# A change to a kernel

A Trainium2 kernel in Tile. Each change is traced through the code before it is run; then its result is given, and at the end why.

## The inputs

From the reference program:

~~~python
D_MODEL = 1024
BATCH = 1
SEQ = 1024
DEPTH = 2
CTX_LEN = 256
GRID_W = 64
BLOCK = 128
WINDOW = 128
ROPE_BASE = 10000.0
NORM_EPS = 1e-6
NEG_INF = -1e30
F32 = jnp.float32
MIX_W = D_MODEL
RW_HEAD = 64
RW_W = MIX_W // 4
RW_HEADS = RW_W // RW_HEAD
RW_DECAY_LORA = 32
RW_ICLR_LORA = 32
RW_GATE_LORA = 64
RW_GN_EPS = 64e-5
DF_W = MIX_W // 4
DF_HEADS = 4
DF_V = DF_W // DF_HEADS
DF_QK = DF_V // 2
GQ_W = MIX_W - RW_W - DF_W
GQ_HEAD = 64
GQ_HEADS = GQ_W // GQ_HEAD
GQ_KV = 2
GQ_GROUP = GQ_HEADS // GQ_KV
D_FF = ((8 * D_MODEL // 3 + 127) // 128) * 128
IN_SIZES = (RW_W, RW_W, RW_W, RW_GATE_LORA, 2 * RW_DECAY_LORA, 2 * RW_ICLR_LORA,
            DF_HEADS * 2 * DF_QK, DF_HEADS * 2 * DF_QK, DF_W,
            GQ_HEADS * GQ_HEAD, GQ_KV * GQ_HEAD, GQ_KV * GQ_HEAD)
IN_W = sum(IN_SIZES)
kernel_name = 'hybrid_rwkv7_diffattn_swa_prefix_dit'
_first_inputs = setup_inputs
_narrow_inputs = setup_inputs
~~~

The reference program's inputs, by name, type and shape:

~~~text
x: float32 [1, 1024, 1024]
c: float32 [1, 1024]
ctx: float32 [1, 256, 1024]
c_ctx: float32 [1024]
ada_w: float32 [2, 1024, 6144]
ada_b: float32 [2, 6144]
norm_g: float32 [2, 4, 1024]
w_in: float32 [2, 1024, 2496]
w_out: float32 [2, 1024, 1024]
rw_conv: float32 [2, 3, 768]
rw_w0: float32 [2, 2, 256]
rw_w_up: float32 [2, 2, 32, 256]
rw_a0: float32 [2, 2, 256]
rw_a_up: float32 [2, 2, 32, 256]
rw_g_up: float32 [2, 64, 256]
rw_k_k: float32 [2, 256]
rw_k_a: float32 [2, 256]
rw_r_k: float32 [2, 4, 64]
rw_ln_g: float32 [2, 256]
rw_ln_b: float32 [2, 256]
df_lambda: float32 [2, 4, 32]
df_norm_g: float32 [2, 64]
gq_sink: float32 [2, 8]
ff_w_gate: float32 [2, 1024, 2816]
ff_w_up: float32 [2, 1024, 2816]
ff_w_down: float32 [2, 2816, 1024]
ff_conv_w: float32 [2, 3, 2816]
ff_conv_b: float32 [2, 2816]
~~~

## The kernel

This version passes the check below. Parts that the changes do not touch are left out, as marked.

~~~python
import math
from contextlib import ExitStack
import numpy as np
import concourse.bass as bass
import concourse.tile as tile
from concourse import mybir
from concourse._compat import with_exitstack
F32 = mybir.dt.float32
F32R = mybir.dt.float32r
BF16 = mybir.dt.bfloat16
I32 = mybir.dt.int32
AF = mybir.ActivationFunctionType
ALU = mybir.AluOpType
AX = mybir.AxisListType
PSUM = bass.MemoryType.PSUM
DRAM = bass.MemoryType.DRAM
D = 1024
T = 1280
NT = 10
NCTX = 2
KD = 8
DFF = 2816
NF = DFF // 128
NEPS = 1e-6
GEPS = 64e-5
CDEC = -0.5 * math.exp(-0.5)
NEG = -1e30
SEGS = ((0, 256), (256, 1024))
DEPTH = 2
IB = 1
QR = 'sync'
QA = 'sync'
QN = 'sync'
QI = 'gpsimd'
SA = (6, 4)
SB = (7, 7)
LAG = 2
VT = ((), (1,3))
YB = 2
QB = 1
PKB = 12
SHARE = 1.0
AHD = (0.3, 0.3)
AHG = (0.05, 0.05)
LEAD = (2, 2)
GQL = (2, 2)
ADS = (4, 4)
HPG = (0, 0)
HPA = (0, 0)
ABF = 8
NLO = "vp"
QF = "sync"
OPX = (1, 3, 5, 7)
VHB = 1
QSB = 3
PTB = 3
GPB = 4
TL = True
BASE = ("hA0", "fB", "x", "xj", "h")
DLD = (1, 1)
OPB = 1, 3, 3
ED = "p"
EX = "v"
EY = "v"
EZ = "p"
ES = "p"
EM = "v"
# ... lines 68 to 71 left out
HB = 2
MRB = "od"
UFB = "ds"
ODB = 1
XB = 2
RRB = 2
PCP = ()
GRAM = 2
ADB = 0
HPO = (4000, 1000)
INV = ('pvp', 'vpp')
RSP = ""
GXB = 2
GDL = (4, 4)
GHI = "v"
GLO = "p"
RT = "x", "x", "dr", "dh", "dl"
NX = 2
FA = 2
RB = 3
UB = 2
DF_HEADS = 4
DF_SCALE = 32 ** -0.5
LN2 = math.log(2.0)
GQ_SCALE = 64 ** -0.5
# ... lines 97 to 113 left out
    same = (t[:, None] // 64) == (t[None, :] // 64)
# ... lines 115 to 136 left out
    for nm, dim in (("df", 32), ("gq", 64)):
# ... lines 138 to 147 left out
class K:
    def __init__(self, ctx, tc, a, out, stop=None):
        self.ctx, self.tc, self.nc, self.a, self.out = ctx, tc, tc.nc, a, out
        self.stop = stop
        ec = ctx.enter_context
        self.cp = ec(tc.tile_pool(name="const", bufs=1))
        self.dp = ec(tc.tile_pool(name="dram", bufs=1, space=DRAM))
        self.sp = ec(tc.tile_pool(name="small", bufs=1))
        self.uid = 0
        self.rs = None
        self.banks, self.pools, self.mp = {}, {}, None
    def nm(self, p):
        self.uid += 1
        return f"{p}{self.uid}"
    def sbuf(self, name, tags=(), side="left"):
        es = ExitStack()
        p = es.enter_context(self.tc.tile_pool(name=name, bufs=1, reuse_waits="tile", side=side))
        for t in tags:
            self.pools[t] = p
            es.callback(self.pools.pop, t)
        if not tags:
            self.mp = p
        return es
    def psum(self, name, banks, side="left"):
        es = ExitStack()
        self.pp = p = es.enter_context(self.tc.tile_pool(name=name, bufs=1, space=PSUM, reuse_waits="tile", side=side))
        for n, (t, k) in banks.items():
            self.banks[n] = (p, t, k)
            es.callback(self.banks.pop, n, None)
        return es
    def al(self, tag, shape, bufs=1, dt=F32, n=None):
        return self.pools.get(tag, self.mp).tile(shape, dt, tag=tag, bufs=bufs, name=self.nm(n or tag))
    def sm(self, shape, tag, bufs=2, dt=F32):
        return self.sp.tile(shape, dt, tag=tag, bufs=bufs, name=self.nm(tag))
    def bk(self, n):
        pool, tag, bufs = self.banks[n if n in self.banks else None]
        return pool.tile([128, 512], F32, tag=tag, bufs=bufs, name=self.nm(n))
    def dram(self, shape, n):
        return self.dp.tile(shape, F32, name=n, tag=n)
    def load(self, out, in_, q=None):
        (q or self.nc.sync).dma_start(out=out, in_=in_)
    def rsqrt(self, y, ss, scale, eps, n, op1=ALU.add, tag="n"):
        v = self.nc.vector
        p = ss.shape[0]
# ... lines 192 to 198 left out
        for _ in range(3):
# ... lines 200 to 208 left out
    def split(self, hi, lo, src, eh, el):
        nc = self.nc
        if eh == "a":
            nc.scalar.activation(hi, src, AF.Copy)
        elif eh == "v":
            nc.vector.tensor_copy(hi, src)
        else:
            nc.gpsimd.tensor_copy(hi, src)
        e = nc.vector if el == "v" else nc.gpsimd
        e.tensor_tensor(out=lo, in0=src, in1=hi, op=ALU.subtract)
    def mm3(self, out, lh, ll, rh, rl, first, last):
        mm = self.nc.tensor.matmul
        mm(out, lh, rh, start=first, stop=False)
        mm(out, lh, rl, start=False, stop=False)
        mm(out, ll, rh, start=False, stop=last)
    def consts(self):
        nc, a = self.nc, self.a
        self.ident = self.cp.tile([128, 128], F32, name="ident", tag="ident")
# ... lines 227 to 238 left out
        self.scr_n = self.dram([3, 128 * 1024], "scr_n")
# ... lines 240 to 243 left out
        nc.scalar.activation(t, r, AF.Tanh, scale=0.5)
        nc.vector.tensor_scalar(out=t, in0=t, scalar1=1.0, scalar2=0.5, op0=ALU.add, op1=ALU.mult)
        nc.vector.tensor_tensor(out=t, in0=t, in1=r, op=ALU.mult)
        ps = self.bk("c")
        nc.tensor.transpose(ps[:, :16], t, self.ident[:16, :16])
        self.sT = self.cp.tile([128, 8, 2], F32, name="sT", tag="sT")
# ... lines 250 to 278 left out
    def ada_first(self):
# ... lines 280 to 304 left out
        A = self.sm([128, 2, 8], "modA", 2)
# ... lines 306 to 308 left out
    def modT(self, l, part):
# ... lines 310 to 315 left out
        ps = self.bk("modT")
# ... lines 317 to 319 left out
        A = self.sm([128, 2, 8], "modA", 2)
# ... lines 321 to 335 left out
        ps = self.bk("par")
# ... lines 337 to 359 left out
    def rw_consts2(self, l):
        nc, a = self.nc, self.a
        c = lambda n, sh, dt=F32: self.al(n, sh, 1, dt)
        self.Rb = [c(f"R{j}", [128, 4, 128]) for j in range(2)]
        for t in self.Rb:
            nc.gpsimd.memset(t, 0.0)
        self.lnp = c("lnp", [128, 2, 256])
        self.load(self.lnp[:, 0], a["rw_ln_g"][l].partition_broadcast(128))
        self.load(self.lnp[:, 1], a["rw_ln_b"][l].partition_broadcast(128))
        self.gup = c("gup", [64, 256])
        self.load(self.gup, a["rw_g_up"][l])
# ... lines 371 to 390 left out
    def mask(self, tag, r):
        m = self.al(tag, [128, 4])
        self.load(m[r:r + 8], self.a["k_mask8"])
        return m
    def gq_consts(self):
        self.mask8 = self.mask("mask8", 64)
        self.identr = self.al("identr", [128, 128], 1, F32R)
        self.nc.vector.tensor_copy(self.identr, self.ident)
        self.band3 = None
    def xsrc(self, i, t):
        if i < 0:
            if t < NCTX:
                return self.a["ctx"][0, t * 128:(t + 1) * 128, :]
            return self.a["x"][0, (t - NCTX) * 128:(t - NCTX + 1) * 128, :]
        return self.scr_x[i][t * 128:(t + 1) * 128, :]
    def norm_hT(self, *args, **kw):
        K.together(self.norm_steps(*args, **kw))
    def norm_rows(self, src, tiles):
# ... lines 409 to 426 left out
        return xs
    def norm_steps(self, src, tiles, A, SH, dst, one=None, hb=HB):
        nc = self.nc
        n = len(tiles)
# ... lines 431 to 443 left out
    GROUPS = (((2, 3, 4), (0, 1)), ((5, 6, 7), (8, 9)))
    def load_hT(self, *args):
        h = []
        K.together(self.load_steps(h, *args))
        return h
    def load_steps(self, h, src, g, half, A, SH):
        tiles = self.GROUPS[g][half]
        n = 128 * len(tiles)
        w = n
        h += [self.al("hB" if half else f"hA{g}", [128, 2, w], 8, F32R) for _ in range(KD)]
        yield from self.norm_steps(src, tiles, A, SH, lambda k: (h[k][:, 0], h[k][:, 1]))
    def wchunk(self, l, cols):
        out = []
        w2 = lambda k: (self.al("wr", [128, 512], 3), self.al("w", [128, 512], 22, F32R, "wh"),
                        self.al("w", [128, 512], 22, F32R, "wl"))
        K.together(self.wsteps(out, l, cols, w2))
        return out
    def wsteps(self, out, l, cols, slots):
        for k in range(KD):
            r, hi, lo = slots(k)
            w = 0
            for c0, n in cols:
                self.load(r[:, w:w + n], self.a["w_in"][l, k * 128:(k + 1) * 128, c0:c0 + n])
                w += n
            self.split(hi[:, :w], lo[:, :w], r[:, :w], "a", "v" if k % 2 else "p")
            out.append((hi, lo))
            yield
    def fm_proj(self, W, o, m, evac, g, halves):
        for i in halves:
            t0, n = self.GROUPS[g][i][0] * 128, len(self.GROUPS[g][i]) * 128
            ps = self.bk("fm")
            for k in range(KD):
                (wh, wl), h = W[k], self.h[i][k]
                self.mm3(ps[:m, :n], wh[:, o:o + m], wl[:, o:o + m], h[:, 0], h[:, 1], k == 0, k == KD - 1)
            evac(ps[:m, :n], slice(t0, t0 + n))
    def rw_proj(self, W, o, j, g, halves):
        def evac(ps, tok):
            st = self.al("stg", [128, 384], 4)[:, :tok.stop - tok.start]
            self.nc.scalar.activation(st, ps, AF.Copy)
            self.load(self.scr_raw[j][:, tok], st)
        self.fm_proj(W, o, 128, evac, g, halves)
    def rw_lora(self, W, o_gd, o_wd, g, halves):
        nc = self.nc
        def egd(ps, tok):
            st = self.al("stg", [128, 384], 4)[:64, :tok.stop - tok.start]
            nc.scalar.activation(st, ps, AF.Tanh, scale=0.5)
            nc.gpsimd.tensor_scalar(out=st, in0=st, scalar1=1.0, scalar2=0.5, op0=ALU.add, op1=ALU.mult)
            self.load(self.scr_sg[:, tok], st)
        def ewa(ps, tok):
            st = self.al("stg", [128, 384], 4)[:, :tok.stop - tok.start]
            nc.scalar.activation(st[0:64], ps[0:64], AF.Tanh)
            nc.vector.tensor_copy(st[64:128], ps[64:128])
            self.load(self.scr_wa[:, tok], st)
        self.fm_proj(W, o_wd, 128, ewa, g, (1, 0))
        self.fm_proj(W, o_gd, 64, egd, g, halves)
    def tm_proj(self, W, i, j, w):
        ps = self.bk("tm")
        c = slice(j * 128, j * 128 + 128)
        for k in range(KD):
            self.mm3(ps[:, :w], self.h[i][k][:, 0, c], self.h[i][k][:, 1, c], W[k][0][:, :w], W[k][1][:, :w], k == 0, k == KD - 1)
        return ps
    def rope(self, dst, ps, tab, g, dim):
        nc = self.nc
        hf = dim // 4
# ... lines 508 to 519 left out
        nc.gpsimd.tensor_tensor(out=dst, in0=t1[:, :w], in1=t2[:, :w], op=ALU.add)
    def parts(self, x, src, n, w, d, scale=1.0):
        nc = self.nc
        xv = x[:, :2 * w].rearrange("p (n s d) -> p n s d", n=n, s=2)
        sv = src.rearrange("p (n d) -> p n d", n=n)
        if scale != 1.0:
            nc.vector.tensor_scalar(out=sv, in0=sv, scalar1=scale, scalar2=None, op0=ALU.mult)
        nc.scalar.activation(xv[:, :, 0], sv, AF.Copy)
        nc.gpsimd.tensor_tensor(out=xv[:, :, 1], in0=sv, in1=xv[:, :, 0], op=ALU.subtract)
# ... lines 529 to 542 left out
    ATTN = ((0, [(960, 512)]), (512, [(1472, 256), (2240, 256)]), (1024, [(1728, 512)]))
    def attn_proj(self, l, g, W0=None, done=None):
# ... lines 545 to 547 left out
        for base, cols in self.ATTN:
            W = W0 if W0 and base == 0 else self.wchunk(l, cols)
            for i, j, t in [(i, j, t) for i in range(2) for j, t in enumerate(self.GROUPS[g][i])]:
# ... lines 551 to 564 left out
                elif base == 512:
                    nc.scalar.activation(o, ps, AF.Copy)
                    if not ctx:
                        self.rope(o[:, 256:384], ps[:, 256:384], self.rope_gq[:, t - NCTX], 2, 64)
# ... lines 569 to 571 left out
                else:
                    if ctx:
                        nc.scalar.activation(o, ps, AF.Copy)
                    else:
                        self.rope(o, ps, self.rope_gq[:, t - NCTX], 8, 64)
                    self.parts(x, o, 8, 512, 64)
                def store(base=base, t=t, x=x, tok=tok):
                    if base == 0:
                        st = self.stacks(x, 8).rearrange("p (a h) t -> p a h t", a=2)
                        for i in range(2):
                            for m in range(2):
                                dst = self.scr_df[i, :, m, :, tok].rearrange("h p t -> p h t")
                                self.load(dst[32 - 32 * i:96 - 32 * i], st[64 * m:64 * m + 64, i])
                                self.load(dst[64 * i:64 * i + 32], st[64 * m:64 * m + 32, i])
                    elif base == 512:
                        st = self.stacks(x[:, 0:256], 2)
                        dst = self.scr_gk[:, :, tok].rearrange("g p t -> p g t")
                        self.load(dst[0:64], st[0:64, 0:2])
                        self.load(dst[64:192], st[:, 0:2])
                    else:
                        self.load(self.scr_gq[t], self.stacks(x, 8))
# ... lines 593 to 599 left out
    def in_rwkv(self, l, g):
        last = l == DEPTH - 1
        hv = (0,) if last and g == 0 else (1, 0)
        W = self.wchunk(l, [(512, 448)])
        self.rw_lora(W, 256, 320, g, hv)
        self.rw_proj(W, 0, 4, g, (1, 0))
        self.rw_proj(W, 128, 5, g, (1, 0))
        W = self.wchunk(l, [(0, 512)])
        for j, h in ((0, hv), (2, (1, 0)), (1, hv), (3, (1, 0))):
            self.rw_proj(W, j * 128, j, g, h)
    def in_start(self, l, src):
        self.mod = self.modT(l, 0) if l else self.ada_first()
        self.h = [[]]
        self.W0 = []
        yield from self.load_steps(self.h[0], src, 0, 0, *self.mod)
    def in_weights(self, l):
        pair = []
        def slots(k):
            hi = self.al("fB", [128, 512], 8, F32R)
            if k > 5:
                lo = self.al("fraw", [128, 512], 2, F32R)
            else:
                if k % 2 == 0:
                    pair[:] = [self.al("fwh", [128, 2, 512], 3, F32R)]
                lo = pair[0][:, k % 2]
            return self.al("cv", [128, 512], 2), hi, lo
        yield from self.wsteps(self.W0, l, self.ATTN[0][1], slots)
    def in_first(self, l, src, done):
        A, SH = self.mod
# ... lines 629 to 637 left out
        for _ in self.attn_proj(l, 0, self.W0, done):
            for _ in range(4):
                next(side, None)
    def in_second(self, l, src):
        nxt = [self.load_hT(src, 1, 0, *self.mod)]
        self.in_rwkv(l, 0)
        self.h = nxt + [self.load_hT(src, 1, 1, *self.mod)]
        self.in_rwkv(l, 1)
    BATCH = ((0, 1, 2, 3), (4, 5, 6, 7, 16, 17, 18, 19), (8, 9, 10, 11, 12, 13, 14, 15))
    def rw_conv(self, ct, pr, v, last, x):
        nc = self.nc
        a = 256 * pr
        raw = self.al("raw" + x, [128, 3, 258], 1)
        j0 = 1 if last and pr == 0 else 0
        lo, hi = (a if pr < 2 else a - 1), (a + 256 if pr in (0, 4) else a + 257)
        if pr < 2:
            nc.gpsimd.memset(raw[:, :, 0:1], 0.0)
        if pr in (0, 4):
            nc.gpsimd.memset(raw[:, :, 257:258], 0.0)
        self.load(raw[:, j0:, lo - a + 1:hi - a + 1],
                  self.scr_raw[2 * j0 + ct:6:2, :, lo:hi].rearrange("j p t -> p j t"), getattr(nc, QR))
        res = []
        for i in range(3):
# ... lines 661 to 665 left out
            w = [self.pt[:, 6 * t + 2 * i + ct:6 * t + 2 * i + ct + 1] for t in range(3)]
            nc.scalar.activation(o, raw[:, i, 1:257], AF.Copy, scale=w[1])
            for t in (0, 2):
                nc.vector.scalar_tensor_tensor(out=o, in0=raw[:, i, t:t + 256], scalar=w[t], in1=o, op0=ALU.mult, op1=ALU.add)
        return res[0], res[1]
    def rw_begin(self):
        two = lambda: [[[None] * 5 for _ in range(2)] for _ in range(2)]
        return dict(v=[self.al("rv", [128, T], 2) for _ in range(2)], pq=two(), kb=two(), R=None,
                    G=[None] * 20, wa={},
                    wc=self.sm([128, 20, 2, 2], "wc", 1),
                    bon=[self.sm([128, 20], "bonus", 2) for _ in range(2)])
    def rw_prep(self, st, ct, pr, last, x=""):
        nc = self.nc
        v, wc = st["v"][ct], st["wc"]
        vv, gp, act, mm = nc.vector, nc.gpsimd, nc.scalar, nc.tensor.matmul
        pt, ph = self.pt, self.ph
        kkw, rkw = pt[:, 22 + ct:23 + ct], pt[:, 26 + ct:27 + ct]
        tmp = lambda sh, n, dt=F32: self.al("rt" + x, sh, self.RTB, dt, n)
        tm1 = lambda sh, n, dt=F32: self.al("r1" + x, sh, 3 if x else 4, dt, n)
        w0c = self.w0b.rearrange("p (d c) -> p d c", d=2)[:, :, ct * 128:ct * 128 + 128]
        w2c = self.lora[0:64].rearrange("p (d c) -> p d c", d=2)[:, :, ct * 128:ct * 128 + 128]
        c0 = pr * 256
        sl = slice(c0, c0 + 256)
        r, k = self.rw_conv(ct, pr, v, last, x)
        if ct == 0:
            st["wa"][pr] = self.al("wa", [128, 256], 2)
            self.load(st["wa"][pr], self.scr_wa[:, sl], getattr(nc, QR))
        wa = st["wa"][pr]
        sq = tm1([128, 256], "sq")
        act.activation(sq, k, AF.Square, scale=kkw)
        pk = self.bk("kn")
        for i in range(2):
# ... lines 698 to 704 left out
        vv.tensor_tensor(out=th, in0=pw.rearrange("p (i d c) -> p i d c", i=2, d=2),
                         in1=w0c.unsqueeze(1).broadcast_to([128, 2, 2, 128]), op=ALU.add)
        act.activation(th, th, AF.Tanh, scale=0.5)
        yield
        thh = tmp([128, 2, 2, 128], "thh", F32R)
        act.activation(thh, th, AF.Copy, bias=1.0)
        thl = tmp([128, 2, 2, 128], "thl", F32R)
        vv.scalar_tensor_tensor(out=thl, in0=th, scalar=1.0, in1=thh, op0=ALU.add, op1=ALU.subtract)
        rx = tm1([128, 4, 64], "rx")
        act.activation(rx, rs.unsqueeze(2).broadcast_to([128, 4, 64]), AF.Copy)
        ps = self.bk("kk")
        for i in range(2):
            nc.tensor.transpose(ps[:, i * 128:i * 128 + 128], rx[:, 2 * i:2 * i + 2].rearrange("p a b -> p (a b)"), self.ident)
        kk = tm1([128, 256], "kk")
        vv.scalar_tensor_tensor(out=kk, in0=k, scalar=kkw, in1=ps[:, :256], op0=ALU.mult, op1=ALU.mult)
# ... lines 720 to 722 left out
        for d in range(2):
            mm(pa[:, d * 256:d * 256 + 256], self.lora[64:128, d * 256 + ct * 128:d * 256 + ct * 128 + 128], wa[64:128],
               start=True, stop=True)
            act.activation(ta[:, d], pa[:, d * 256:d * 256 + 256], AF.Tanh, scale=0.5,
                           bias=ph[:, 2 * d + ct:2 * d + ct + 1])
        kb2 = k.unsqueeze(1).broadcast_to([128, 2, 256])
        kd = tmp([128, 2, 256], "kd")
        act.activation(kd, ta, AF.Identity, scale=ph[:, 4 + ct:5 + ct], bias=ph[:, 6 + ct:7 + ct])
        vv.tensor_tensor(out=kd, in0=kd, in1=kb2, op=ALU.mult)
        vv.scalar_tensor_tensor(out=ta, in0=ta, scalar=1.0, in1=kk.unsqueeze(1).broadcast_to([128, 2, 256]),
                                op0=ALU.add, op1=ALU.mult)
        yield
        for d in range(2):
# ... lines 736 to 740 left out
            ea = tmp([128, 512], "ea")
            act.activation(ea, pc, AF.Exp, scale=CDEC)
            eb = tm1([128, 256], "eb")
            act.activation(eb, pc[:, 0:256], AF.Exp, scale=-CDEC)
            if (pr, d) in ((1, 1), (4, 0)):
                slot = ("pkC", 2) if (pr, ct) == (1, 0) else ("pkD", 6)
            else:
                slot = ("pkA", 10) if pr in (0, 2) or (pr, ct) == (1, 0) else ("pkB", PKB)
            pq = self.al(slot[0], [128, 4, 128], slot[1], n="pq")
            kb = self.al(slot[0], [128, 4, 128], slot[1], n="kb")
            s0 = 4 * pr if d == 0 else (0 if pr == 0 else 20 - 4 * pr)
            if d == 0:
                f = lambda ap: ap.rearrange("p (c t) -> p c t", c=4)
                fq = f
                gp.tensor_copy(wc[:, s0:s0 + 4, ct, 0], ea[:, 63:256:64])
            else:
                f = lambda ap: ap[:, ::-1].rearrange("p (c t) -> p c t", c=4)
                fq = lambda ap: ap.rearrange("p (c t) -> p c t", c=4)[:, ::-1, :]
                gp.tensor_copy(wc[:, s0:s0 + 4, ct, 1], ea[:, 0:256:64][:, ::-1])
            gp.tensor_tensor(out=pq[:, :, 64:128], in0=f(kk), in1=f(ea[:, 256:512]), op=ALU.mult)
            vv.tensor_tensor(out=kb[:, :, 0:64], in0=f(kd[:, d]), in1=f(eb), op=ALU.mult)
            vv.tensor_tensor(out=kb[:, :, 64:128], in0=f(ta[:, d]), in1=f(eb), op=ALU.mult)
            gp.tensor_tensor(out=pq[:, :, 0:64], in0=fq(r), in1=fq(ea[:, 0:256]), op=ALU.mult)
            pi = pr if d == 0 else 4 - pr
            st["pq"][ct][d][pi], st["kb"][ct][d][pi] = pq, kb
            yield
        bs = tm1([128, 256], "bs")
        gp.tensor_tensor(out=bs, in0=kd[:, 0], in1=kd[:, 1], op=ALU.add)
        vv.scalar_tensor_tensor(out=bs, in0=bs, scalar=rkw, in1=r, op0=ALU.mult, op1=ALU.mult)
        bon = self.bk("bon")
        for i in range(2):
            mm(bon[:, 2 * i:2 * i + 2], bs[:, i * 128:i * 128 + 128], self.cols[:, 0:2], start=True, stop=True)
        vv.tensor_copy(st["bon"][ct][:, 4 * pr:4 * pr + 4], bon[:, :4])
        yield
    @staticmethod
    def chunk(d, s):
        return s if d == 0 else (16 + s if s < 4 else s - 4)
    def rw_system(self, st, ct, b, p0):
        nc = self.nc
        nv = self.scr_n[b].rearrange("(s u z i j) -> s z i u j", u=8, z=2, i=32, j=32)
        dst = self.scr_n[b].rearrange("(s d c h z i j) -> c h z i (s d) j", d=2, c=2, h=2, z=2, i=32, j=32)
        for h in range(2):
            ps = self.bk("sys")
            hp = slice(64 * h, 64 * h + 64)
            for i in range(4):
                for d in range(2):
                    c = self.chunk(d, self.BATCH[b][p0 + i])
                    x = (2 * i + d) * 64
                    nc.tensor.matmul(ps[64:128, x:x + 64], st["kb"][ct][d][c // 4][hp, c % 4, 64:128],
                                     st["pq"][ct][d][c // 4][hp, c % 4, 64:128], start=True, stop=True)
            o = self.al("rt", [128, 8, 64], self.RTB, n="nm")
            nc.scalar.activation(o[64:128], ps[64:128].rearrange("p (n c) -> p n c", n=8), AF.Copy, scale=-0.5)
            for z in range(2):
                self.load(dst[ct, h, z, :, 2 * p0:2 * p0 + 8], o[64 + 32 * z:96 + 32 * z, :, 32 * z:32 * z + 32], getattr(nc, QN))
        yield
    def rw_inverse(self, b):
        nc = self.nc
        vv = nc.vector if INV[self.l][b] == "v" else nc.gpsimd
        n = len(self.BATCH[b]) * 16
        N = self.al("N", [128, 32, 32])[:n]
        self.load(N, self.scr_n[b, :n * 1024].rearrange("(p i j) -> p i j", i=32, j=32), getattr(nc, QI))
        Y = self.al("Y", [128, 32, 32])[:n]
        yf = Y.rearrange("p i j -> p (i j)")
        nc.gpsimd.memset(yf, 0.0)
        nc.gpsimd.memset(yf[:, 0:1024:33], 1.0)
        tmp = self.al("invt", [128, 256])[:n]
        yield
        for j in range(31, 0, -1):
            w = 32 - j
            o = tmp[:, 0:j * w].rearrange("p (a b) -> p a b", b=w)
            vv.tensor_tensor(out=o, in0=N[:, 0:j, j].unsqueeze(2).broadcast_to([n, j, w]),
                             in1=Y[:, j, j:32].unsqueeze(1).broadcast_to([n, j, w]), op=ALU.mult)
            vv.tensor_tensor(out=Y[:, 0:j, j:32], in0=Y[:, 0:j, j:32], in1=o, op=ALU.add)
            if j % IB == 0:
                yield
        si = self.scr_i[b, :, :n * 1024]
        self.load(si[0], yf, getattr(nc, QI))
        nc.scalar.activation(N, Y.rearrange("p i j -> p j i"), AF.Copy)
        self.load(si[1], N.rearrange("p i j -> p (i j)"), getattr(nc, QI))
    def rw_gram(self, st, s):
        nc = self.nc
        mm, vv = nc.tensor.matmul, nc.vector
        b = [i for i in range(3) if s in self.BATCH[i]][0]
        p = self.BATCH[b].index(s)
        G = st["G"][s] = self.al("G", [128, 8, 128], self.GB)
        for h in range(2):
            ps = self.bk("gram")
            hp = slice(64 * h, 64 * h + 64)
            for d in range(2):
                c = self.chunk(d, s)
                for ct in range(2):
                    x = (2 * d + ct) * 128
                    mm(ps[:, x:x + 128], st["kb"][ct][d][c // 4][hp, c % 4], st["pq"][ct][d][c // 4][hp, c % 4], start=True, stop=True)
            vv.tensor_tensor(out=G[:, h:8:2].rearrange("p (d c) t -> p d c t", d=2), in0=ps.rearrange("p (d c t) -> p d c t", d=2, c=2),
                             in1=self.gmask.unsqueeze(2).broadcast_to([128, 2, 2, 128]), op=ALU.mult)
        if p % 4 == 0:
            st["XT"] = XT = self.al("XT", [128, 32, 32], self.XTB)
            self.load(XT[64:96], self.scr_i[b, 1].rearrange("(n z i j) -> z i n j", z=2, i=32, j=32)[0][:, 8 * p:8 * p + 32], nc.scalar)
        XT = st["XT"]
        ps = self.bk("off")
        m1 = XT[96:128].rearrange("p n j -> p (n j)")[:, p % 4 * 256:p % 4 * 256 + 256]
        for u in range(8):
            mm(ps[96:128, u * 32:u * 32 + 32], G[64:96, u, 96:128], XT[64:96, p % 4 * 8 + u], start=True, stop=True)
        nc.scalar.activation(m1, ps[96:128, 0:256], AF.Copy)
        iv = self.scr_i[b, 0].rearrange("(s u z i j) -> s z i u j", u=8, z=2, i=32, j=32)
        for z in range(2):
            self.load(G[64 + 32 * z:96 + 32 * z, :, 64 + 32 * z:96 + 32 * z], iv[p, z], nc.scalar)
        for u in range(8):
            mm(ps[64:96, 256 + u * 32:288 + u * 32], m1[:, u * 32:u * 32 + 32], G[96:128, u, 96:128], start=True, stop=True)
        nc.scalar.activation(G[64:96, :, 96:128], ps[64:96, 256:512].rearrange("p (u j) -> p u j", u=8), AF.Copy)
    GB, XTB, RTB = 2, 1, 6
    def rw_kv(self, st, s):
        nc = self.nc
        kv = st["kv", s] = self.al("kv", [128, 2, 512], 2)
        cs = [self.chunk(d, s) for d in range(2)]
        x = 64 * (19 - cs[1])
        if s < 19:
            dg = self.al("dg", [128, 4, 128], 1)
            nc.gpsimd.tensor_tensor(out=dg, in0=self.ident.unsqueeze(1).broadcast_to([128, 4, 128]),
                                    in1=st["wc"][:, s].rearrange("p c d -> p (c d)").unsqueeze(2).broadcast_to([128, 4, 128]), op=ALU.mult)
        for ct in range(2):
# ... lines 862 to 864 left out
            for d in range(2):
                if s < 19:
                    nc.tensor.matmul(pb[:, d * 128:d * 128 + 128], st["kb"][ct][d][cs[d] // 4][:, cs[d] % 4], dg[:, 2 * ct + d],
                                     start=True, stop=True)
                vsrc = st["v"][ct][:, 64 * cs[0]:64 * cs[0] + 64] if d == 0 else vr
                nc.tensor.transpose(pb[0:64, 256 + d * 128:384 + d * 128], vsrc, self.ident)
            if s < 19:
                nc.scalar.activation(kv[:, ct, 0:256], pb[:, 0:256], AF.Copy, scale=self.cols[:, 2:3])
            nc.scalar.activation(kv[0:64, ct, 256:512], pb[0:64, 256:512], AF.Copy)
    def rw_step(self, st, s, last):
        nc = self.nc
        mm, vv, act = nc.tensor.matmul, nc.vector, nc.scalar
        gt, kv = st["G"][s], st["kv", s]
        cs = [self.chunk(d, s) for d in range(2)]
        R = st["R"]
        wc = st["wc"][:, s].rearrange("p c d -> p (c d)")
        CD = [(ct, d, (2 * ct + d) * 128) for ct in range(2) for d in range(2)]
        if R is not None:
            if s < 19:
                Rw = self.al("Rw", [128, 4, 64], 1)
                for h in range(2):
                    hp = slice(64 * h, 64 * h + 64)
                    nc.gpsimd.tensor_tensor(out=Rw[hp], in0=R[hp, :, 64 * h:64 * h + 64],
                                            in1=wc[hp].unsqueeze(2).broadcast_to([64, 4, 64]), op=ALU.mult)
        pv = self.bk("y")
        for ct, d, x in CD:
            for h in range(2):
                mm(pv[64:128, x + 64 * h:x + 64 * h + 64], gt[0:64, 4 * d + 2 * ct + h, 64:128],
                   kv[0:64, ct, 256 + d * 128 + h * 64:320 + d * 128 + h * 64], start=True, stop=True)
        ys = self.al("ys", [128, 512], 2)
        act.activation(ys[64:128], pv[64:128], AF.Copy)
        if R is not None:
            py = self.bk("y")
            for ct, d, x in CD:
                mm(py[:, x:x + 128], st["pq"][ct][d][cs[d] // 4][:, cs[d] % 4], R[:, x // 128], start=True, stop=True)
            vv.tensor_tensor(out=ys[64:128], in0=py[64:128], in1=ys[64:128], op=ALU.add)
            act.activation(ys[0:64], py[0:64], AF.Copy)
        yield
        px = self.bk("y")
        for ct, d, x in CD:
            for h in range(2):
                mm(px[64:128, x + 64 * h:x + 64 * h + 64], gt[64:128, 4 * d + 2 * ct + h, 64:128],
                   ys[64:128, x + 64 * h:x + 64 * h + 64], start=True, stop=True)
        vv.tensor_copy(kv[64:128, :, 256:512], px[64:128].rearrange("p (c x) -> p c x", c=2))
        yield
        if s < 19:
            pr = self.bk("y")
            for ct, d, x in CD:
                mm(pr[:, x:x + 128], kv[:, ct, d * 128:d * 128 + 128], kv[:, ct, 256 + d * 128:384 + d * 128], start=True, stop=True)
            Rn = st["R"] = self.Rb[s % len(self.Rb)]
            for h in range(2):
                hp = slice(64 * h, 64 * h + 64)
                o, i = Rn[hp, :, 64 * h:64 * h + 64], pr[hp].rearrange("p (n v) -> p n v", n=4)[:, :, 64 * h:64 * h + 64]
                if R is None:
                    vv.tensor_copy(o, i)
                else:
                    vv.tensor_tensor(out=o, in0=i, in1=Rw[hp], op=ALU.add)
            yield
        if last and s < 4:
            return
        po = self.bk("y")
        for ct, d, x in CD:
            for h in range(2):
                mm(po[0:64, x + 64 * h:x + 64 * h + 64], gt[:, 4 * d + 2 * ct + h, 0:64],
                   kv[:, ct, 256 + d * 128 + h * 64:320 + d * 128 + h * 64], start=True, stop=True)
        os = self.al("os", [64, 512], 1)
        if R is None:
            act.activation(os, po[0:64], AF.Copy)
        else:
            vv.tensor_tensor(out=os, in0=po[0:64], in1=ys[0:64], op=ALU.add)
        for d in range(2):
            nat = cs[d] if d == 0 else 19 - cs[d]
            self.load(self.scr_o[d, 64 * nat:64 * nat + 64].rearrange("p (c x) -> p c x", c=2),
                      os.rearrange("p (c d x) -> p d c x", c=2, d=2)[:, d])
        yield
    def rw_readout(self, st, tiles, tag="rt", bufs=6, end=False):
        nc = self.nc
        vv, gp, act, mm = nc.vector, nc.vector if end else nc.gpsimd, nc.scalar, nc.tensor.matmul
        tmp = lambda sh, n, dt=F32: self.al(tag, sh, bufs, dt, n)
        sl = slice(tiles[0], tiles[1] + 1, tiles[1] - tiles[0])
        sg = tmp([64, 2, 128], "sg")
        self.load(sg, self.scr_sg.rearrange("p (t c) -> p t c", c=128)[:, sl])
# ... lines 947 to 967 left out
        for ct in range(2):
            for i, t in enumerate(tiles):
                c = (2 * ct + i) * 128
                nc.tensor.transpose(pv[:, c:c + 128], st["v"][ct][:, t * 128:t * 128 + 128], self.ident)
            vv.tensor_tensor(out=bv[:, :, 2 * ct:2 * ct + 2], in0=pv[:, ct * 256:ct * 256 + 256].rearrange("p (t h v) -> p t h v", t=2, h=2),
                             in1=st["bon"][ct].rearrange("p (t h) -> p t h", h=2)[:, sl].unsqueeze(3).broadcast_to([128, 2, 2, 64]),
# ... lines 974 to 982 left out
    def sooner(self, g, offset):
        while True:
            with self.tc.high_priority(offset) if offset else ExitStack():
                x = next(g, self)
            if x is self:
                return
            yield x
    @staticmethod
    def together(*gs):
        gs = list(gs)
        while gs:
            for g in list(gs):
                if next(g, gs) is gs:
                    gs.remove(g)
    EARLY = ("rv", "cols", "gmask", "tri", "lora", "w0b", "raw", "rk", "wa", "r1", "th", "rt", "pkA", "pkC", "N", "Y", "invt")
    @staticmethod
    def beside(*gs):
        gs = list(gs)
        while gs:
            for g in list(gs):
                if next(g, gs) is gs:
                    gs.remove(g)
                else:
                    yield
    @staticmethod
    def chain(*gs):
        return (x for g in gs for x in g)
    def rw_first(self, l, last):
        self.rw_consts(l)
        st = self.st = self.rw_begin()
        prep = lambda pr, ct: self.rw_prep(st, ct, pr, last)
        yield from prep(0, 0)
        yield from prep(0, 1)
        for ct in range(2):
            yield from self.rw_system(st, ct, 0, 0)
        yield from prep(1, 0)
        yield from self.rw_inverse(0)
    def rw_rest(self, l, last):
        st = self.st
        self.rw_consts2(l)
        chain, tg = self.chain, self.together
        prep = lambda pr, ct, x="": self.rw_prep(st, ct, pr, last, x)
        system = lambda b, p0: chain(*(self.rw_system(st, ct, b, p0) for ct in range(2)))
        read = lambda *tiles, end=False: chain(*(self.rw_readout(st, t, *(("pkB", PKB, True) if end else ())) for t in tiles))
        ahead = chain(prep(4, 0), prep(1, 1), prep(4, 1), system(1, 0), system(1, 4),
# ... lines 1028 to 1053 left out
    DF_TAGS = ("ks", "qs", "p", "vh", "dy", "dsq", "doT", "mask8d", "fold", "dnm", "dL", "dmn", "dtot", "dnl", "lni", "lne", "dss", "drs", "ms",
               "aw", "am", "ab")
    def cast(self, out, in_):
        self.nc.gpsimd.dma_start(out=out, in_=in_)
    def ones(self, k, r):
        self.nc.gpsimd.memset(k[r:r + 8].bitcast(F32), 1.0)
    def max_rows(self, q, r, nm, n, mask, bank="mT"):
        nc = self.nc
        ms = self.al("ms", [128, 8], 3, F32R)
        if n < 4:
            nc.gpsimd.memset(ms.bitcast(F32), 0.0)
        nc.vector.tensor_copy(ms[:, 0:n], nm)
        nc.vector.tensor_tensor(out=ms[:, 4:4 + n], in0=nm, in1=ms[:, 0:n], op=ALU.subtract)
        ps = self.bk(bank)
        nc.tensor.matmul(ps[r:r + 8, 0:128], ms.bitcast(F32), self.ident, start=True, stop=True)
        nc.vector.tensor_tensor(out=q[r:r + 8].rearrange("p (b t) -> p b t", b=n),
                                in0=ps[r:r + 8, 0:128].unsqueeze(1).broadcast_to([8, n, 128]),
                                in1=mask[r:r + 8, 0:n].unsqueeze(2).broadcast_to([8, n, 128]), op=ALU.mult)
    def unflip(self, o, n, d, tag, bank="yT"):
        nc = self.nc
        s = self.al(tag, [65, 512], 1, n="oT")[:d]
        nc.scalar.activation(s[:, :n * 128], o[0:d, :n * 128], AF.Copy)
        ps = self.bk(bank)
        for i in range(n):
            nc.tensor.transpose(ps[:, i * d:i * d + d], s[:, i * 128:i * 128 + 128], self.ident[0:d, 0:d])
        return ps[:, :n * d].rearrange("p (t d) -> p t d", t=n)
    DELAY = 3
# ... lines 1081 to 1102 left out
    def blend(*gs):
        gs = [[0.0, i, t, g] for i, (g, t) in enumerate(gs)]
        while gs:
            x = min(gs)
            c = next(x[3], None)
            if c is None:
                gs.remove(x)
            else:
                x[0] += c / x[2]
    @staticmethod
    def limit(g, cost):
        while cost > 0:
            c = next(g, None)
            if c is None:
                return
            cost -= c
            yield c
    @staticmethod
    def flush(late, n):
        while len(late) > n:
            late.pop(0)()
    def neg_log(self, y, L, n):
        v = self.nc.vector
        it = self.al("lni", [128, 8], 2, I32)[:, :n]
        e = self.al("lne", [128, 8], 2)[:, :n]
        v.tensor_copy(y, L.bitcast(I32))
        v.tensor_scalar(out=y, in0=y, scalar1=-LN2 / (1 << 23), scalar2=LN2 * (127 - 0.043), op0=ALU.mult, op1=ALU.add)
        for _ in range(3):
            self.nc.scalar.activation(e, y, AF.Exp)
            v.tensor_tensor(out=e, in0=e, in1=L, op=ALU.mult)
            v.scalar_tensor_tensor(out=y, in0=y, scalar=1.0, in1=e, op0=ALU.add, op1=ALU.subtract)
    def df_units(self, l, late):
        nc = self.nc
        vv, act, gp, mm = nc.vector, nc.scalar, nc.gpsimd, nc.tensor.matmul
# ... lines 1137 to 1139 left out
        for hd in range(DF_HEADS):
            hs = {}
            def head(hd=hd, hs=hs):
                self.flush(late, 0)
                k = self.al("ks", [128, 2, T], 1, F32R)
                self.cast(k[0:96], self.scr_df[1, hd].rearrange("m r t -> r m t"))
                self.ones(k, 96)
                hs["K"] = [k[:, m] for m in range(2)]
                hs["v"] = self.al("vh", [128, NT, 64], VHB)
                self.load(hs["v"], self.scr_v[hd].rearrange("(t p) d -> p t d", p=128))
            def finish(o, t0, nt, hd=hd):
                y = self.al("dy", [128, 4, 64], 1)[:, :nt]
                vv.tensor_copy(y, o)
                sq = self.al("dsq", [128, 4, 64], 1)[:, :nt]
                gp.tensor_tensor(out=sq, in0=y, in1=y, op=ALU.mult)
                ss, rs = self.al("dss", [128, 4], 2)[:, :nt], self.al("drs", [128, 4], 2)[:, :nt]
                vv.tensor_reduce(out=ss, in_=sq, axis=AX.X, op=ALU.add)
                self.rsqrt(rs, ss, 1.0 / 64, NEPS, nt, tag="d")
                gp.tensor_tensor(out=sq, in0=y, in1=rs.unsqueeze(2).broadcast_to([128, nt, 64]), op=ALU.mult)
                gp.tensor_tensor(out=sq, in0=sq, in1=self.dng.unsqueeze(1).broadcast_to([128, nt, 64]), op=ALU.mult)
                self.load(self.scr_y[t0 * 128:(t0 + nt) * 128, 256 + hd * 64:320 + hd * 64].rearrange("(t p) d -> p t d", p=128), sq)
            for gi, (t0, nt) in enumerate(groups):
                nk = 2 if t0 < NCTX else NT
                us = {}
                def scores(t0=t0, nt=nt, nk=nk, us=us, hs=hs, first=gi == 0, head=head, hd=hd):
# ... lines 1165 to 1173 left out
                    K2 = hs["K"]
                    def chunk(c, m, i, s):
                        act.activation(s, s, AF.Exp, bias=nm[:, c, m, i:i + 1],
                                       accum_out=L[:, c, m, i:i + 1])
# ... lines 1178 to 1217 left out
                def values(t0=t0, nt=nt, nk=nk, us=us, hs=hs, finish=finish):
# ... lines 1219 to 1222 left out
                    def result():
                        s = self.al("doT", [128, 512], 1)[:, :w]
                        act.activation(s, o[:, :w], AF.Copy)
                        u = self.bk(UFB)
                        for i in range(nt):
                            mm(u[:, i * 64:i * 64 + 64], s[:, i * 128:i * 128 + 128], self.fold, start=True, stop=True)
                        finish(u[:, :nt * 64].rearrange("p (t d) -> p t d", t=nt), t0, nt)
                    for j in range(nk):
# ... lines 1231 to 1240 left out
                        pair.append((j, p))
                        def product(pair=tuple(pair)):
                            for j, p in pair:
                                r = 64 * (j % 2)
                                mm(o[r:r + 64, :w], v[:, j], p[:, 0, :w], start=j < 2, stop=j >= nk - 2)
                            if j == nk - 1:
                                result()
# ... lines 1248 to 1255 left out
    def gq_units(self, l, late):
        nc = self.nc
        vv, act, gp, mm = nc.vector, nc.scalar, nc.gpsimd, nc.tensor.matmul
        t1 = 2 if l == DEPTH - 1 else 0
        units = []
        H = [{}, {}]
        for qt, g in ((qt, g) for qt in range(t1, NT) for g in range(2)):
# ... lines 1263 to 1282 left out
            def scores(g=g, qt=qt, kts=kts, us=us, hs=hs, head=head):
                if qt == t1:
                    head()
                KH, KL = hs["K"]
# ... lines 1287 to 1296 left out
                def prod(o, h, k0, n):
                    hc = slice(h * 128, h * 128 + 128)
                    for i0, i1 in ((k0, min(k0 + n, 6)), (max(k0, 6), k0 + n)):
                        if i0 < i1:
                            c, x = slice((i0 % 6) * 128, (i0 % 6 + i1 - i0) * 128), slice((i0 - k0) * 128, (i1 - k0) * 128)
                            mm(o[:, x], q1[:, hc], KH[i0 // 6][:, c], start=True, stop=False)
                            mm(o[:, x], q2[0:64, hc], KL[i0 // 6][0:64, c], start=False, stop=True)
# ... lines 1304 to 1323 left out
            def values(g=g, qt=qt, kts=kts, us=us, hs=hs):
                KH, KL = hs["K"]
                q1, q2 = us["q1"], us["q2"]
                o = self.bk("o")
                def result():
                    es = self.al("ges", [128, 4], 2)
                    vv.scalar_tensor_tensor(out=es, in0=us["nm"], scalar=GQ_SCALE, in1=self.sink[:, 4 * g:4 * g + 4], op0=ALU.mult, op1=ALU.add)
                    act.activation(es, es, AF.Exp)
                    u = self.unflip(o, 4, 65, "xj")
                    vv.tensor_tensor(out=es, in0=u[:, :, 64], in1=es, op=ALU.add)
                    vv.reciprocal(out=es, in_=es)
                    y = self.al("gy", [128, 4, 64], 1)
                    vv.tensor_tensor(out=y, in0=u[:, :, 0:64], in1=es.unsqueeze(2).broadcast_to([128, 4, 64]), op=ALU.mult)
                    self.load(self.scr_y[qt * 128:qt * 128 + 128, 512 + g * 256:768 + g * 256], y.rearrange("p h d -> p (h d)"))
# ... lines 1338 to 1351 left out
                    def product(i=i, kt=kt, p=p):
                        v = hs["v"][kt]
                        mm(o[0:65], v[:, 0:65], p[:, 1], start=i == 0, stop=False)
                        mm(o[0:64], v[:, 65:129], p[:, 1], start=False, stop=False)
                        mm(o[0:65], v[:, 0:65], p[:, 0], start=False, stop=i == len(kts) - 1)
                        if i == len(kts) - 1:
                            result()
# ... lines 1359 to 1376 left out
    def op_weights(self, l):
# ... lines 1378 to 1380 left out
        for i, t in enumerate(slots):
# ... lines 1382 to 1392 left out
            yield
    def outproj(self, l, src, dst, A2):
        nc = self.nc
        last = l == DEPTH - 1
# ... lines 1397 to 1399 left out
        self.rs, sums = self.sm([128, NT], "rows", 2), self.sm([128, 2, NT], "rsum", 1)
        def rows(t0, t1):
            nc.vector.tensor_tensor(out=sums[:, 0, t0:t1], in0=sums[:, 0, t0:t1], in1=sums[:, 1, t0:t1], op=ALU.add)
            self.rsqrt(self.rs[:, t0:t1], sums[:, 0, t0:t1], 1.0 / D, NEPS, t1 - t0)
# ... lines 1404 to 1418 left out
        tiles = list(range(NCTX if last else 0, NT))
# ... lines 1420 to 1433 left out
            def end(t=t, o=o, gate=gate, x=x, junk="xj" if t == NT - 1 else "fu"):
                self.post(o, self.sm([128, 4], "oss", 3), self.sm([128, 1], "ors", 3), gate, x,
                          self.scr_x[dst][t * 128:t * 128 + 128, :], junk)
                for h in range(2):
                    nc.scalar.activation(self.al(junk, [128, 512], UB if junk == "fu" else 1, BF16), x[:, h * 512:h * 512 + 512], AF.Square, accum_out=sums[:, h, t:t + 1])
# ... lines 1439 to 1449 left out
        def finish():
            end()
            rows(rest, NT)
        return blk, finish
    FFN = (
# ... lines 1455 to 1463 left out
    def ffn_blocks(self, g):
        n = self.FFN[self.l][g][0]
        return {b: [self.al(t, [128, 2, n], 8, F32R, "h" + b) for _ in range(4)]
                for b, t in (("11", "hA0"), ("21", "hA0"), ("22", "fB"), ("T3", "fB"))}
    def ffn_first(self, src, A, SH):
        n, subs, zeros, halo, nb = self.FFN[self.l][0]
        blk = self.ffn_blocks(0)
        for half, z in zeros:
            for b in ("22", "T3") if half else ("11", "21"):
                for t in blk[b]:
                    self.nc.gpsimd.memset(t[:, :, z:z + 1].bitcast(F32), 0.0)
        self.edge = self.sm([128, KD], "edge", 1)
        subs += ((nb,), ((*halo, 0, 1),)),
        return blk, [(ts[0], ts[-1] + 1, self.ffn_part(src, ts, segs, A, SH, blk)) for ts, segs in subs]
    def ffn_rows(self, src, tiles, r=128, slots=None):
        xs = []
        for t in tiles:
            x = (self.al("x", [128, D], self.xb) if slots is None else self.al(slots, [128, D], 3, n="x"))[:r]
            self.load(x, self.xsrc(src, t)[:r])
            self.nc.vector.tensor_scalar(out=x, in0=x, scalar1=self.rs[:r, t:t + 1], scalar2=None, op0=ALU.mult)
            xs.append(x)
        return xs
# ... lines 1486 to 1501 left out
                    def put(name):
                        o = blk[name][kk]
                        self.split(o[:, 0, c0:c0 + w], o[:, 1, c0:c0 + w], h, "v", "p")
# ... lines 1505 to 1516 left out
        n, subs, zeros, halo, _ = self.FFN[self.l][1]
# ... lines 1518 to 1575 left out
    PROD = dict(P1=("11", "11"), P2=("12", "21"), P3=("S4", "22"), P4=("22", "T4"), P5=("S1", "T1"), P6=("S2", "T2"), P7=("S3", "T3"))
    ORDER = ("P1", "P2", "P6", "P3", "P7", "P4", "P5")
    FIRST = ("P1", "P2", "P3", "P7", "P6", "P4", "P5")
    LAST = ("P6", "P5", "P4", "P1", "P2", "P3", "P7")
    def ffn(self, l, src, A, SH, dst, nxt, before):
        nc, a = self.nc, self.a
        vv, act, gp, mm = nc.vector, nc.scalar, nc.gpsimd, nc.tensor.matmul
        last = l == DEPTH - 1
        nm = self.nm
# ... lines 1585 to 1588 left out
        W = 2 * n
# ... lines 1590 to 1594 left out
        for g in range(2):
# ... lines 1596 to 1600 left out
            def steps(f, order):
# ... lines 1602 to 1606 left out
                def blocks(names, p):
                    for i, b in enumerate(names):
                        wt[b] = [x[:, 4 * i:4 * i + 4] for x in p]
# ... lines 1610 to 1629 left out
                P = {}
                def add(o, x, y, op=ALU.add):
                    vv.tensor_tensor(out=o, in0=x, in1=y, op=op)
# ... lines 1633 to 1695 left out
            def up_gate(f):
                K.together(steps(f, self.ORDER))
            def load_down(f):
                r = ft([128, D], "dr", 1)
                self.load(r, a["ff_w_down"][l, f * 128:f * 128 + 128, :])
                hi, lo = ft([128, D], "dh", 2, F32R), ft([128, D], "dl", 2, F32R)
                self.split(hi, lo, r, "a", ED)
                wd[f] = (hi, lo)
# ... lines 1704 to 1729 left out
                def square(i, j):
                    act.activation(ft([128, D], "xj", 1, BF16), ys[i], AF.Square, accum_out=sums[:, j, i:i + 1])
# ... lines 1732 to 1868 left out
ARGS = ["x", "c", "ctx", "c_ctx", "ada_w", "ada_b", "norm_g", "w_in", "w_out", "rw_conv", "rw_w0", "rw_w_up",
        "rw_a0", "rw_a_up", "rw_g_up", "rw_k_k", "rw_k_a", "rw_r_k", "rw_ln_g", "rw_ln_b", "df_lambda",
        "df_norm_g", "gq_sink", "ff_w_gate", "ff_w_up", "ff_w_down", "ff_conv_w", "ff_conv_b"]
CONSTS = ["k_ident", "k_gmask", "k_tri", "k_cols", "k_band", "k_mask8", "k_rope_df", "k_rope_gq"]
@with_exitstack
def kernel_body(ctx: ExitStack, tc: tile.TileContext, *args):
    names = ARGS + CONSTS
    K(ctx, tc, dict(zip(names, args)), args[-1]).run()
def kernel(**inputs):
# ... lines 1878 to 1882 left out
    hc = host_consts()
    arrays, args = {}, []
    for name in ARGS + CONSTS:
        arr = np.ascontiguousarray(np.asarray(inputs[name] if name in ARGS else hc[name]))
        arrays[f"in_{name}_dram"] = arr
        args.append(nc.dram_tensor(f"in_{name}_dram", arr.shape, _mybir.dt.from_np(arr.dtype), kind="ExternalInput").ap())
    args.append(nc.dram_tensor("out_0_dram", (1, 1024, 1024), F32, kind="ExternalOutput").ap())
# ... lines 1890 to 1894 left out
~~~

## The check

Each version is built for the chip and then run in the instruction-level simulator with its race detector on. The run must end, and the outputs must be finite and agree with the reference within bounds. A version can fail by a data race, a semaphore race, a deadlock, NaN or inf, wrong values, a read of memory that it has not written, or a refusal by the build. The simulator fills memory that was never written with NaN and refuses most reads of bytes that still belong to an earlier tile. Tile gives a tile its slot at its first write; tiles of one tag take their slots in the order in which the code first writes them, while other ready work may be reordered; a deadlock over slots is found when the kernel is built.

## Change 1, to the kernel above

~~~diff
--- before.py
+++ after.py
@@ -777,21 +777,23 @@
         return s if d == 0 else (16 + s if s < 4 else s - 4)
     def rw_system(self, st, ct, b, p0):
         nc = self.nc
-        nv = self.scr_n[b].rearrange("(s u z i j) -> s z i u j", u=8, z=2, i=32, j=32)
-        dst = self.scr_n[b].rearrange("(s d c h z i j) -> c h z i (s d) j", d=2, c=2, h=2, z=2, i=32, j=32)
+        dst = self.scr_n[b].rearrange("(s d c h z i j) -> c d z i h s j", d=2, c=2, h=2, z=2, i=32, j=32)
+        ps = self.bk("sys")
         for h in range(2):
-            ps = self.bk("sys")
             hp = slice(64 * h, 64 * h + 64)
             for i in range(4):
+                x = (4 * h + i) * 64
                 for d in range(2):
                     c = self.chunk(d, self.BATCH[b][p0 + i])
-                    x = (2 * i + d) * 64
-                    nc.tensor.matmul(ps[64:128, x:x + 64], st["kb"][ct][d][c // 4][hp, c % 4, 64:128],
+                    nc.tensor.matmul(ps[64 * d:64 * d + 64, x:x + 64], st["kb"][ct][d][c // 4][hp, c % 4, 64:128],
                                      st["pq"][ct][d][c // 4][hp, c % 4, 64:128], start=True, stop=True)
-            o = self.al("rt", [128, 8, 64], self.RTB, n="nm")
-            nc.scalar.activation(o[64:128], ps[64:128].rearrange("p (n c) -> p n c", n=8), AF.Copy, scale=-0.5)
+        o = self.al("rt", [128, 2, 4, 64], self.RTB, n="nm")
+        nc.scalar.activation(o.rearrange("p h n c -> p (h n c)"), ps, AF.Copy, scale=-0.5)
+        for d in range(2):
             for z in range(2):
-                self.load(dst[ct, h, z, :, 2 * p0:2 * p0 + 8], o[64 + 32 * z:96 + 32 * z, :, 32 * z:32 * z + 32], getattr(nc, QN))
+                r = 64 * d + 32 * z
+                for h in range(2):
+                    self.load(dst[ct, d, z, :, h, p0:p0 + 4], o[r:r + 32, h, :, 32 * z:32 * z + 32], getattr(nc, QN))
         yield
     def rw_inverse(self, b):
         nc = self.nc
@@ -823,14 +825,15 @@
         b = [i for i in range(3) if s in self.BATCH[i]][0]
         p = self.BATCH[b].index(s)
         G = st["G"][s] = self.al("G", [128, 8, 128], self.GB)
-        for h in range(2):
-            ps = self.bk("gram")
-            hp = slice(64 * h, 64 * h + 64)
-            for d in range(2):
-                c = self.chunk(d, s)
-                for ct in range(2):
-                    x = (2 * d + ct) * 128
-                    mm(ps[:, x:x + 128], st["kb"][ct][d][c // 4][hp, c % 4], st["pq"][ct][d][c // 4][hp, c % 4], start=True, stop=True)
+        pair = [self.bk("gram") for _ in range(2)]
+        for d in range(2):
+            c = self.chunk(d, s)
+            for ct in range(2):
+                x = (2 * d + ct) * 128
+                for h in range(2):
+                    hp = slice(64 * h, 64 * h + 64)
+                    mm(pair[h][:, x:x + 128], st["kb"][ct][d][c // 4][hp, c % 4], st["pq"][ct][d][c // 4][hp, c % 4], start=True, stop=True)
+        for h, ps in enumerate(pair):
             vv.tensor_tensor(out=G[:, h:8:2].rearrange("p (d c) t -> p d c t", d=2), in0=ps.rearrange("p (d c t) -> p d c t", d=2, c=2),
                              in1=self.gmask.unsqueeze(2).broadcast_to([128, 2, 2, 128]), op=ALU.mult)
         if p % 4 == 0:
@@ -910,7 +913,9 @@
         if s < 19:
             pr = self.bk("y")
             for ct, d, x in CD:
-                mm(pr[:, x:x + 128], kv[:, ct, d * 128:d * 128 + 128], kv[:, ct, 256 + d * 128:384 + d * 128], start=True, stop=True)
+                for h in range(2):
+                    hc = slice(d * 128 + 64 * h, d * 128 + 64 * h + 64)
+                    mm(pr[64 * h:64 * h + 64, x + 64 * h:x + 64 * h + 64], kv[:, ct, hc], kv[:, ct, 256 + hc.start:256 + hc.stop], start=True, stop=True)
             Rn = st["R"] = self.Rb[s % len(self.Rb)]
             for h in range(2):
                 hp = slice(64 * h, 64 * h + 64)
~~~

### Trace

1. The diff, hunk by hunk.
- Hunk 1, `rw_system`: the unused `nv` goes; `dst` is re-viewed as `c d z i h s j`; one `self.bk("sys")` tile now serves both `h`; outputs move to `ps[64 * d:64 * d + 64, x:x + 64]` with `x = (4 * h + i) * 64`; one ScalarE copy fills an "rt" tile `[128, 2, 4, 64]`; eight stores into `scr_n`.
- Hunk 2, `rw_gram`: two "gram" PSUM tiles are taken together as `pair`; `h` becomes the innermost matmul loop; the two masked copies into `G` follow all eight matmuls.
- Hunk 3, `rw_step`: each matmul into `pr` (tag of "y") splits into two with 64 output columns and 64 output partitions.

2. Hunk 1, values. Does each block reach the same `scr_n` address as before? The input pattern `(s d c h z i j)` is unchanged. The old store wrote `dst[ct, h, z, :, 2 * p0:2 * p0 + 8]`, dims i, (s d), j, from block `n = 2 * i + d`, so s = p0 + i. The new store writes `dst[ct, d, z, :, h, p0:p0 + 4]`, dims i, s, j, shape [32, 4, 32]. Its source `o[r:r + 32, h, :, 32 * z:32 * z + 32]` is [32, 4, 32]. For d=0, z=0: r=0, columns 0:32. For d=0, z=1: r=32, columns 32:64. For d=1, z=1: r=96, rows 32:64 of the d=1 block, columns 32:64. These are the diagonal sub-blocks. In `o`, (h, n) sits at column (4h + n)·64, equal to `x`. The s extent: the last dim of `scr_n` is 128·1024, d·c·h·z·i·j is 16·1024, so s has 8 entries; p0=4 gives 4:8, in range. The mapping agrees.

3. Hunk 1, coverage of the read. The copy reads all of `ps`, 128 partitions by 512 columns. h=0, i=0 writes x=0:64 on partitions 0:64 (d=0) and 64:128 (d=1); h=0, i=3 writes 192:256; h=1, i=0 writes 256:320; h=1, i=3 writes 448:512. Sixteen blocks of 64×64 fill the bank, so nothing unwritten is read. Every matmul has `start=True, stop=True`, so a later start clears bits and leaves finished data alone. The "rt" tile is 512 fp32, 2048 bytes per partition, as `[128, 8, 64]` was, and one is taken per call instead of two.

4. Hunk 1, row tiles in one bank. Both operands are sliced `[hp, c % 4, 64:128]` with `hp = slice(64 * h, 64 * h + 64)`. The Trainium skill, "TensorE: Matmul & The Clock Gate", states that the row position of a tile comes from the start partition of the operands, and that matmuls in distinct row groups run concurrently. So h=0 is row tile 0 and h=1 is row tile 64. Before, `ps = self.bk("sys")` stood inside the `h` loop, and each row tile had its own PSUM tile. Now the issue sequence is:
- matmul 7 (h=0, i=3, d=0): rows 0:64, partitions 0:64, columns 192:256;
- matmul 8 (h=0, i=3, d=1): rows 0:64, partitions 64:128, columns 192:256;
- matmul 9 (h=1, i=0, d=0): rows 64:128, partitions 0:64, columns 256:320;
- matmul 10 (h=1, i=0, d=1): rows 64:128, partitions 64:128, columns 256:320.

Matmuls 7 and 9 write quadrants 0 and 1 of one bank from different row tiles; 8 and 10 do so in quadrants 2 and 3. All are 64×64 tiles, one tiling mode, with 64 fp32 columns each.

5. What keeps 7 from 9, and 8 from 10? The columns are disjoint, so no data dependency joins them, and the loop has no other instruction between them. Tile gives two TensorE instructions queue order only. Matmuls start and end in program order, but that lets them be in flight together. The Trainium skill, "PSUM — Partial Sum Buffer", says that different row tiles cannot access the same bank at the same time, that software must synchronise them, that a different address in the same bank and quadrant still collides, and that such a pair raised the collision error at four or more fp32 columns. Should work from another generator be scheduled between them, it adds no wait either. The writes of the two row tiles into the "sys" bank are unordered: a PSUM bank conflict. It is first met at `self.rw_system(st, ct, 0, 0)` in `rw_first`, ct=0, layer 0.

6. Hunk 2, banks. `pair[h]` gives row tile 0 and row tile 64 separate live tiles, hence separate banks, so the alternation h=0, h=1 does not collide. Each tile gets x = 0, 128, 256, 384 over 128 partitions, fully written before its `vv.tensor_tensor`. Operands and `G[:, h:8:2]` are unchanged.

7. Hunk 2, slots. Two "gram" tiles are now live at once: `pair[0]` is released only after its VectorE read, which needs its last matmul (d=1, ct=1), issued in the code after the first write of `pair[1]`. With a single slot the first write of `pair[1]` would wait for that release; whether this could form a cycle at build is not traced here. The bank table is in `run`, which is left out. The printed constant `GRAM = 2` would fit two slots, though no printed line uses it. No fault follows from the printed lines.

8. Hunk 3. For ct=0, d=0, h=0: `hc` = 0:64, stationary `kv[:, 0, 0:64]`, moving `kv[:, 0, 256:320]`, output `pr[0:64, 0:64]`. For h=1: `hc` = 64:128, moving 320:384, output `pr[64:128, 64:128]`. For ct=1, d=1, h=1: x=384, `hc` = 192:256, moving 448:512, output `pr[64:128, 448:512]`. These equal the diagonal blocks of the old 128×128 product. The reader takes `pr[hp].rearrange("p (n v) -> p n v", n=4)[:, :, 64 * h:64 * h + 64]`, exactly those blocks, so the unwritten off-diagonal halves are never read. The operands span all 128 partitions, one row tile; the two `h` are column tiles on disjoint quadrants, which may share a bank. The `kv` columns read are the same set as before, written in `rw_kv` and by `vv.tensor_copy(kv[64:128, :, 256:512], ...)`.

9. Weighing. Addresses, coverage and sizes hold in all three hunks. The slot question of step 7 would come first, at build, but rests on unprinted lines. The conflict of steps 4 and 5 follows from printed lines and stands in every call of `rw_system`, the first of them ahead of any `rw_gram` or `rw_step`. The forecast is a failure by a PSUM bank conflict between row tiles 0 and 64 in the shared "sys" tile.

Verdict before the run: it fails with a data race (chance of passing: 14 in 100).

### Result

The version failed with a data race.

~~~text
PsumBankConflict: PSUM bank conflict (core 0): PE WRITE(sys760_3705) and the earlier PE WRITE(sys760_3705) both use PSUM bank 0, partitions 0-31, and nothing orders them: the earlier instruction is PE instruction #1802 and engine PE is only synchronized with PE instructions through #1763. PSUM collision: two Tensor Engine matmuls from different row tiles (stationary operands at SBUF partitions 0 and 64, tiling mode 64x64) write the same PSUM bank quadrant (partitions 0-63 and 0-63) without ordering. The PE array runs different row tiles of one tiling mode concurrently; on trn2 this is NRT error 1004 (PSUM_COLLISION) at 4 or more fp32 columns per matmul and silently wrong sums at 1-2 columns.
Prior Instruction I-3712 :  PE Matmult out=[dt.float32@sys760_3705_set+192:[[512, 64], [1, 64]]] in=[dt.float32@pq605_3040_set+448:[[512, 64], [1, 64]], dt.float32@kb606_3041_set+448:[[512, 64], [1, 64]]] start_tensor_calc=True stop_tensor_calc=True tile_size=(64, 64) tile_position=(0, 0) 
Current Instruction I-3714 :  PE Matmult out=[dt.float32@sys760_3705_set+256:[[512, 64], [1, 64]]] in=[dt.float32@pq605_3040_set+32832:[[512, 64], [1, 64]], dt.float32@kb606_3041_set+32832:[[512, 64], [1, 64]]] start_tensor_calc=True stop_tensor_calc=True tile_size=(64, 64) tile_position=(64, 0) 
~~~

## Trying a fix

Steps 4 and 5 found this fault: I-3712 (column 192, `tile_position=(0, 0)`) is matmul 7, I-3714 (column 256, `(64, 0)`) matmul 9, in `sys760_3705`. Repair: one "sys" tile per `h`, copied before the next, so even one slot suffices; stores and both `d` halves stay.

~~~diff
--- before.py
+++ after.py
@@ -779,15 +779,15 @@
         nc = self.nc
         dst = self.scr_n[b].rearrange("(s d c h z i j) -> c d z i h s j", d=2, c=2, h=2, z=2, i=32, j=32)
-        ps = self.bk("sys")
+        o = self.al("rt", [128, 2, 4, 64], self.RTB, n="nm")
         for h in range(2):
+            ps = self.bk("sys")
             hp = slice(64 * h, 64 * h + 64)
             for i in range(4):
-                x = (4 * h + i) * 64
+                x = i * 64
                 for d in range(2):
                     c = self.chunk(d, self.BATCH[b][p0 + i])
                     nc.tensor.matmul(ps[64 * d:64 * d + 64, x:x + 64], st["kb"][ct][d][c // 4][hp, c % 4, 64:128],
                                      st["pq"][ct][d][c // 4][hp, c % 4, 64:128], start=True, stop=True)
-        o = self.al("rt", [128, 2, 4, 64], self.RTB, n="nm")
-        nc.scalar.activation(o.rearrange("p h n c -> p (h n c)"), ps, AF.Copy, scale=-0.5)
+            nc.scalar.activation(o[:, h].rearrange("p n c -> p (n c)"), ps[:, 0:256], AF.Copy, scale=-0.5)
         for d in range(2):
             for z in range(2):
~~~

Each "sys" tile now holds one row tile: the next either has another bank or waits for the copy that releases the slot. Eight 64×64 blocks fill the 256 columns read, and two copies fill `o`. The tag is taken twice per call, as in the passing kernel. The failing version got through its build, so the paired "gram" tiles have their slots. The remaining risk is a hidden fault in the new stores or in the later hunks, whose addresses check out. Chance of passing: 91 in 100.

The patched version passed the check.

The pass confirms that one "sys" tile per `h` removes the conflict and that the paired "gram" tiles, the split `pr` matmuls and the new `scr_n` stores hold together in the simulator; the patched version was not run on a chip, and no run tested a hunk alone. The patch cures the fault. It gives up the bank shared by both `h` and the single ScalarE copy, now two per call.

## Why change 1 failed

The rule that decides the case is from the Trainium skill, "PSUM — Partial Sum Buffer": different row tiles may not access one bank at the same time, and software must synchronise them. Before the change each `h` took its own "sys" tile, so the row tiles had different banks, or a reused slot waited for its ScalarE copy. A chip would be harmed too: the page reports error 1004 at four or more fp32 columns, and these matmuls write 64.

The trace in hindsight. Steps 4 and 5 decided it: they named the colliding pair and found that queue order alone stood between its two matmuls. One sentence of step 5 goes too far: work of another generator scheduled between the two could bring a wait that orders them, and only the message shows that no wait did so here.

Step 7 rested on left-out lines, the bank table in `run`, and read `GRAM = 2` as a likely slot count. The result settles that doubt: the failing version built, so `pair` formed no slot cycle. The first run stopped at the "sys" bank, but the patched version keeps the `rw_gram` and `rw_step` changes and the `dst` view, and its pass agrees with steps 2, 6 and 8 in the simulator.

To carry over. When matmul outputs share a PSUM bank, compare the start partitions of the operands: matmuls from different row tiles of one tiling mode that write the same quadrant of that bank can collide even on disjoint columns, unless a wait or an explicit drain orders them.
